# Transformer block: two FFN halves around latent attention and gated convolution

A Trainium2 kernel in raw Bass for eight cores, and a series of changes to it. Each change is traced through the code, then its result is given.

The program steps through feed-forward and mixer stages over eight groups of 512 tokens per core, in the order that `stage_order` gives. PE does the matmuls into eight PSUM banks, ACT and DVE evacuate them and compute norms, softmax and gates, Pool loads weight pieces into the column ring `ring`, and SP moves activations between HBM and `xres`. Side work for the next stage is cut into small functions and placed in numbered slots of the current stage. The class `FW` records readers and writers of each `Dep` in one program order, and each engine's list gets semaphore waits for the events it depends on. Every wait on a compute engine names an event already emitted, and each DMA counts 16 on its semaphore.

## The inputs

The reference program's inputs, by name, type and shape, before any split over the cores:

~~~text
x: float32 [16, 2048, 1024]
positions: int32 [16, 2048]
ffn1_norm: float32 [1024]
ffn1_w_gate: float32 [1024, 2816]
ffn1_w_up: float32 [1024, 2816]
ffn1_w_down: float32 [2816, 1024]
mix_norm: float32 [1024]
w_in: float32 [1024, 5792]
gate_bias: float32 [2048]
q_a_norm: float32 [384]
w_uq: float32 [384, 768]
kv_a_norm: float32 [256]
w_uk: float32 [256, 512]
w_uv: float32 [256, 512]
q_head_norm: float32 [96]
k_head_norm: float32 [96]
w_proj_attn: float32 [512, 1024]
conv_w: float32 [3, 1024]
w_proj_conv: float32 [1024, 1024]
w_out: float32 [1024, 1024]
ffn2_norm: float32 [1024]
ffn2_w_gate: float32 [1024, 2816]
ffn2_w_up: float32 [1024, 2816]
ffn2_w_down: float32 [2816, 1024]
~~~

## The kernel

This version passes the check below. Parts that the changes do not touch are left out, as marked.

~~~python
import math
import numpy as np
import concourse.bass as bass
import concourse.mybir as mybir
from concourse.bass_utils import run_bass_kernel_spmd
F32 = mybir.dt.float32
BF16 = mybir.dt.bfloat16
I32 = mybir.dt.int32
AF = mybir.ActivationFunctionType
ALU = mybir.AluOpType
AX = mybir.AxisListType
NCORES = 8
S = 2048
D = 1024
DFF = 2816
NH = 8
DQK = 96
QL = 384
KVL = 256
TOK = 4096
G = 512
TPG = G // 128
NG = TOK // G
GPS = S // G
NTILE = TOK // 128
NFC = DFF // 128
EPS = 1e-6
NSLOT = 4
SLOTF = 5632
SM_SHIFT = math.sqrt(96.0)
KR = [(0, 4), (4, 11), (11, 22)]
NDELAY = 2
P_G1, P_GM, P_G2 = 0, 8, 16
P_GQ, P_GKV = 24, 27
P_GQH, P_GKH = 29, 125
P_GB = 221
P_CW = 237
P_INVF = 261
P_ID = 277
P_TRI = 405
P_GQC = 533
P_GKC = 534
NPAR = 535
class Dep:
    __slots__ = ("name", "w", "r", "excl")
    def __init__(self, name="", excl=False):
        self.name = name
        self.w = {}
        self.r = {}
        self.excl = excl
class Eng:
    def __init__(self, name):
        self.name = name
        self.sem = None
        self.count = 0
        self.ops = []
        self.known = {}
class FW:
    def __init__(self, nc):
        self.nc = nc
        self.sems = {}
        self.E = {k: Eng(k) for k in ("pe", "act", "dve", "pool", "sp")}
        for k, e in self.E.items():
            if k != "sp":
                e.sem = self.new_sem("e_" + k)
        self.dma_vals = {}
        self.nwaits = 0
        self.nops = 0
    def new_sem(self, name):
        self.sems[name] = self.nc.alloc_semaphore(name)
        return name
    def new_dma_sem(self, name):
        k = self.new_sem("d_" + name)
        self.dma_vals[k] = 0
        return k
    def _collect(self, eng, reads, writes):
        deps = {}
        def add(semk, val):
            if deps.get(semk, 0) < val:
                deps[semk] = val
# ... lines 81 to 99 left out
    def _emit_waits(self, eng, deps):
        for semk, val in deps.items():
            if eng.known.get(semk, 0) >= val:
                continue
            for e2 in self.E.values():
                if e2.sem == semk:
                    assert val <= e2.count, f"wait on unsignaled event {semk} {val}>{e2.count}"
            eng.known[semk] = val
            h = self.sems[semk]
            eng.ops.append(lambda e, h=h, val=val: e.wait_ge(h, val))
            self.nwaits += 1
    @staticmethod
    def _flat(lst):
        out = []
        for d in lst:
            if isinstance(d, (list, tuple)):
                out.extend(FW._flat(d))
            else:
                out.append(d)
        return out
    def op(self, engname, fn, reads=(), writes=(), signal=True):
        eng = self.E[engname]
        reads = self._flat(reads)
        writes = self._flat(writes)
        self._emit_waits(eng, self._collect(eng, reads, writes))
        self.nops += 1
        if signal:
            eng.count += 1
            val = eng.count
            h = self.sems[eng.sem]
            eng.ops.append(lambda e, fn=fn, h=h: fn(e).then_inc(h, 1))
        else:
            val = eng.count + 1
            eng.ops.append(lambda e, fn=fn: fn(e))
        ev = (val, eng.name)
        for d in writes:
            d.w = {eng.sem: ev}
            d.r = {}
        for d in reads:
            if any(d is w_ for w_ in writes):
                continue
            d.r[eng.sem] = ev
        return ev
    def dma(self, issuer, semk, fns, reads=(), writes=()):
        eng = self.E[issuer]
        reads = self._flat(reads)
        writes = self._flat(writes)
        self._emit_waits(eng, self._collect(eng, reads, writes))
        h = self.sems[semk]
        for fn in fns:
            self.dma_vals[semk] += 16
            eng.ops.append(lambda e, fn=fn, h=h: fn(e).then_inc(h, 16))
        ev = (self.dma_vals[semk], "dma:" + semk)
        for d in writes:
            d.w = {semk: ev}
            d.r = {}
        for d in reads:
            if any(d is w_ for w_ in writes):
                continue
            d.r[semk] = ev
        return ev
    def wait(self, engname, reads):
        eng = self.E[engname]
        self._emit_waits(eng, self._collect(eng, self._flat(reads), ()))
    def final_wait(self, engname, semks):
        eng = self.E[engname]
        for semk in semks:
            h = self.sems[semk]
            v = self.dma_vals[semk]
            if v > 0:
                eng.ops.append(lambda e, h=h, v=v: e.wait_ge(h, v))
    def replay(self):
        with self.nc.Block() as block:
            @block.tensor
            def _(e):
                for f in self.E["pe"].ops:
                    f(e)
            @block.scalar
            def _(e):
                for f in self.E["act"].ops:
                    f(e)
            @block.vector
            def _(e):
                for f in self.E["dve"].ops:
                    f(e)
            @block.gpsimd
            def _(e):
                for f in self.E["pool"].ops:
                    f(e)
            @block.sync
            def _(e):
                for f in self.E["sp"].ops:
                    f(e)
FFN_GU = 2 * 8 * 128
FFN_D = NFC * 128
RING = 14336
UQKV = 3 * 768 + 2 * 1024
NWS = 16
def piece_sizes():
# ... lines 199 to 212 left out
    return sz
def stage_order(ng):
    st = [("f1", 0)]
    if ng > 1:
        st.append(("f1", 1))
    for g in range(ng):
        st.append(("mx", g))
        if g >= 1 and g + 1 < ng:
            st.append(("f1", g + 1))
        st.append(("f2", g))
    return st
def pack_weights(inp):
    f32 = np.float32
    def kt(w):
        K, N = w.shape
        return w.reshape(K // 128, 128, N).transpose(1, 0, 2)
# ... lines 229 to 259 left out
    sz = piece_sizes()
    for n, F in sz.items():
        assert pieces[n].shape[1] == F, (n, pieces[n].shape, F)
    return np.ascontiguousarray(np.concatenate([pieces[n] for n in sz], axis=1), dtype=f32)
def pack_params(inp):
    f32 = np.float32
    par = np.zeros((128, NPAR), f32)
    def col(v, n):
        return np.asarray(v, f32).reshape(n, 128).T
    par[:, P_G1:P_G1 + 8] = col(inp["ffn1_norm"], 8)
    par[:, P_GM:P_GM + 8] = col(inp["mix_norm"], 8)
    par[:, P_G2:P_G2 + 8] = col(inp["ffn2_norm"], 8)
# ... lines 272 to 288 left out
def build_program(ng=NG, order=None):
    recording = order is None
    order = [] if recording else order
    nc = bass.Bass("TRN2", target_bir_lowering=False)
    sizes = piece_sizes()
    offs = {}
    o = 0
    for n, F in sizes.items():
        offs[n] = o
        o += F
    WTOT = o
    x_d = nc.dram_tensor("x", [NG, 128, 8, G], F32, kind="ExternalInput").ap()
    pos_d = nc.dram_tensor("pos", [128, NTILE], I32, kind="ExternalInput").ap()
    par_d = nc.dram_tensor("par", [128, NPAR], F32, kind="ExternalInput").ap()
    ws_d = nc.dram_tensor("ws", [128, WTOT], F32, kind="ExternalInput").ap()
    out_d = nc.dram_tensor("out", [NG, 128, 8, G], F32, kind="ExternalOutput").ap()
    fw = FW(nc)
    sb = nc.alloc_sbuf_tensor
    op = fw.op
    par = sb("par_sb", [128, NPAR], F32)
    d_parg = Dep("parg")
    d_par = [Dep("par"), d_parg]
    pos_t = sb("pos_sb", [128, NTILE], I32)
    d_pos = Dep("pos")
    identb = sb("identb", [128, 128], BF16)
    d_id = Dep("id")
    trib = sb("trib", [128, 128], BF16)
    d_tri = Dep("tri")
    sinT = sb("sinT", [128, NTILE, 16], F32)
    cosT = sb("cosT", [128, NTILE, 16], F32)
    d_sin, d_cos = Dep("sin"), Dep("cos")
    negM = sb("negM", [128, 1], F32)
    d_negM = Dep("negM")
# ... lines 322 to 326 left out
    d_x = [[Dep(f"x{i}_{c}") for c in range(8)] for i in range(2)]
    hTb = [sb(f"hT{i}", [128, 8, G], BF16) for i in range(2)]
    d_hTb = [[Dep(f"hT{i}_{c}") for c in range(8)] for i in range(2)]
    actT = sb("actT", [128, NFC, G], BF16)
    d_act = [Dep(f"act{c}") for c in range(NFC)]
    KT = sb("KT", [128, NH, S], BF16)
    d_KT = [Dep(f"KT{t}") for t in range(S // 128)]
    Vc = sb("Vc", [128, S // 128, NH, 65], BF16)
    d_V = [Dep(f"V{t}") for t in range(S // 128)]
    QT = sb("QT", [128, NH, G], BF16)
    d_QT = [Dep(f"QT{t}") for t in range(TPG)]
    attn_tok = sb("attn_tok", [128, TPG, 512], BF16)
    d_atok = [Dep(f"atok{t}") for t in range(TPG)]
    attnT = sb("attnT", [128, 4, G], BF16)
    d_attnT = [Dep(f"attnT{t}") for t in range(TPG)]
    convT = sb("convT", [128, 8, G], BF16)
    d_conv = [Dep(f"conv{c}") for c in range(8)]
    mrgT = QT
    d_mrg = [Dep(f"mrg{c}") for c in range(8)]
    carry = sb("carry", [128, 8, 2], F32)
    d_carry = [Dep(f"carry{c}") for c in range(8)]
    ring = sb("ring", [128, RING], BF16)
    s_w = [fw.new_dma_sem(f"w{i}") for i in range(NWS)]
    uqkv = sb("uqkv", [128, UQKV], BF16)
    d_uqkv = Dep("uqkv")
    wqv = uqkv[:, 0:2304].rearrange("p (k n) -> p k n", k=3)
    wkv = uqkv[:, 2304:4352].rearrange("p (k n) -> p k n", k=2)
    sqb = [sb(f"sq{i}", [128, G], F32) for i in range(2)]
    d_sq = [Dep(f"sq{i}") for i in range(2)]
    onesB = sb("onesB", [128, 128], BF16)
    d_onesB = Dep("onesB")
    accs = [sb(f"acc{i}", [128, G], F32) for i in range(2)]
    d_accs = [Dep(f"acc{i}") for i in range(2)]
    sqv = [t[:].bitcast(BF16) for t in sqb]
    acc3 = [sqv[0][:, 0:512], sqv[0][:, 512:1024], sqv[1][:, 0:512]]
    d_acc3 = [d_sq[0], d_sq[0], d_sq[1]]
# ... lines 363 to 387 left out
    def act_view(c0, nch, dtype, n):
        ap = actT[:, c0:c0 + nch, :].rearrange("p a b -> p (a b)")
        if dtype == F32:
            ap = ap.bitcast(F32)
        return ap[:, 0:n], [d_act[c] for c in range(c0, c0 + nch)]
    conv_f = convT[:].rearrange("p a b -> p (a b)")
    SQ = conv_f[:, 0:3072].bitcast(F32).rearrange("p (h d) -> p h d", h=16)
# ... lines 395 to 407 left out
    for i in range(4):
        a_, d_ = act_view(18 + i, 1, BF16, 512)
        pt.append(a_)
        d_pt.append(d_)
    rec = sb("rec", [128, 4], F32)
    d_rec = Dep("rec")
    units = [act_view(2 * u, 2, F32, 512) for u in range(8)]
    xcs = [units[0][0], units[1][0]]
    d_xcs = [units[0][1], units[1][1]]
    zb = [units[2][0], units[3][0]]
    d_zb = [units[2][1], units[3][1]]
    ubv = [act_view(8 + 3 * i, 3, F32, 514) for i in range(2)]
    ub = [u[0] for u in ubv]
    d_ub = [u[1] for u in ubv]
    sa = [units[0][0], units[1][0]]
    d_sa = [units[0][1], units[1][1]]
# ... lines 424 to 439 left out
    banks = [nc.alloc_psum_tensor(f"bank{i}", [128, 512], F32) for i in range(8)]
    d_bank = [Dep(f"bank{i}", excl=True) for i in range(8)]
    ALLB = tuple(range(8))
    def psum(pool=ALLB):
        i = pools.get(pool, 0)
        pools[pool] = i + 1
        i = pool[i % len(pool)]
        return banks[i], d_bank[i]
    def bview(bank):
        return bank[:].bitcast(BF16).rearrange("p (a b) -> p a b", a=8)
    s_set = fw.new_dma_sem("set")
    s_uq = fw.new_dma_sem("uq")
    s_xin = [[fw.new_dma_sem(f"xin{i}_{c}") for c in range(8)] for i in range(2)]
    s_xout = [[fw.new_dma_sem(f"xout{i}_{c}") for c in range(8)] for i in range(2)]
    ws = {"next": 0, "use": 0, "head": 0, "live": [], "old": [], "held": []}
    wdep = {}
    def w_fill(limit=None):
        while ws["next"] < (len(order) if limit is None else limit):
            i = ws["next"]
            F = sizes[order[i]]
            off = ws["head"]
            if off + F > RING:
                off = 0
            for (a, b, j) in ws["live"]:
                if a < off + F and off < b:
                    return
            if i >= NWS and any(j <= i - NWS for (_, _, j) in ws["live"]):
                return
            kill = [e for e in ws["old"] if e[0] < off + F and off < e[1]]
            ws["old"] = [e for e in ws["old"] if not (e[0] < off + F and off < e[1])]
            extra = [wdep[j] for (_, _, j) in kill]
            if i >= NWS:
                extra.append(wdep[i - NWS])
            d = Dep(f"wp{i}")
            wdep[i] = d
            wo_ = offs[order[i]]
            fw.dma("pool", s_w[i % NWS],
                   [lambda e, off=off, wo_=wo_, F=F: e.dma_start(out=ring[:, off:off + F], in_=ws_d[:, wo_:wo_ + F])],
                   writes=[d] + extra)
            ws["live"].append((off, off + F, i))
            ws["next"] += 1
            ws["head"] = off + F
    def w_release(i):
        for e in ws["live"]:
            if e[2] == i:
                ws["live"].remove(e)
                ws["old"].append(e)
                return
    def w_get(name, keep=()):
        if recording:
            order.append(name)
            return ring[:, 0:sizes[name]], Dep("none")
        i = ws["use"]
        ws["use"] += 1
        assert order[i] == name, (order[i], name)
        for (hn, hi) in list(ws["held"]):
            if hn not in keep:
                w_release(hi)
                ws["held"].remove((hn, hi))
        w_fill()
        assert i in wdep, ("weight piece not issued", name)
        ws["held"].append((name, i))
        off = [e[0] for e in ws["live"] if e[2] == i][0]
        return ring[:, off:off + sizes[name]], wdep[i]
    def rsqrt_small(dst, d_dst, src, d_src, n, mul):
        ra = n_ra[:, 0:n]
        op("act", lambda e: e.activation(out=ra, in_=src, func=AF.Ln, scale=mul, bias=epsT[:]),
           reads=[d_src, d_epsT], writes=[d_nra])
        op("act", lambda e: e.activation(out=dst, in_=ra, func=AF.Exp, scale=-0.5), reads=[d_nra], writes=[d_dst])
    def norm_sq(xb, c, ai=0):
        dst, d_dst = (accs[ai], d_accs[ai]) if c == 0 else (sqb[c % 2], d_sq[c % 2])
        op("act", lambda e: e.activation(out=dst[:], in_=xres[xb][:, c, :], func=AF.Square),
           reads=[d_x[xb][c]], writes=[d_dst])
    def norm_add(c, ai=0):
        acc, d_acc = accs[ai], d_accs[ai]
        b = c % 2
        op("dve", lambda e: e.tensor_tensor(out=acc[:], in0=acc[:], in1=sqb[b][:], op=ALU.add),
           reads=[d_acc, d_sq[b]], writes=[d_acc])
    def norm_stat(xb, c, ai=0):
        norm_sq(xb, c, ai)
        if c > 0:
            norm_add(c, ai)
    def gain_only(xb, hb, gcol, c, eng, d_g):
        g_ = par[:, gcol + c:gcol + c + 1]
        if eng == "act":
            op("act", lambda e: e.activation(out=hTb[hb][:, c, :], in_=xres[xb][:, c, :], func=AF.Copy, scale=g_),
               reads=[d_x[xb][c], d_g], writes=[d_hTb[hb][c]])
        else:
            op("dve", lambda e: e.tensor_scalar(out=hTb[hb][:, c, :], in0=xres[xb][:, c, :], scalar1=g_, scalar2=None, op0=ALU.mult),
               reads=[d_x[xb][c], d_g], writes=[d_hTb[hb][c]])
    def ln_table():
        op("act", lambda e: e.activation(out=n_ra[:, 0:1], in_=epsT[:], func=AF.Ln), reads=[d_epsT], writes=[d_nra])
    def rms_of(pb, dpb):
        op("act", lambda e: e.activation(out=rbc[:], in_=pb[:], func=AF.Ln, bias=epsT[:]),
           reads=[dpb, d_epsT], writes=[d_rbc])
        op("act", lambda e: e.activation(out=rbc[:], in_=rbc[:], func=AF.Exp, scale=-0.5),
           reads=[d_rbc], writes=[d_rbc])
    def norm_direct(pb, dpb):
        op("pe", lambda e: e.matmul(pb[:], lhsT=onesD[:], rhs=accs[0][:], start=True, stop=False),
           reads=[d_ones, d_accs[0]], writes=[dpb], signal=False)
        op("pe", lambda e: e.matmul(pb[:], lhsT=onesD[:], rhs=sqb[1][:], start=False, stop=True),
           reads=[d_ones, d_sq[1]], writes=[dpb])
        rms_of(pb, dpb)
    def norm_finish(pool):
        pb, dpb = psum(pool)
        for i in range(3):
            op("pe", lambda e, i=i: e.matmul(pb[:], lhsT=onesB[:], rhs=acc3[i], start=(i == 0), stop=(i == 2)),
               reads=[d_onesB, d_acc3[i]], writes=[dpb], signal=(i == 2))
        rms_of(pb, dpb)
    def norm_split(ai=0, parts=None):
        acc, d_acc = accs[ai], d_accs[ai]
        p3, d3 = (acc3, d_acc3) if parts is None else parts
        op("dve", lambda e: e.tensor_copy(out=p3[0], in_=acc[:]), reads=[d_acc], writes=[d3[0]])
        op("dve", lambda e: e.tensor_tensor(out=acc[:], in0=acc[:], in1=p3[0], op=ALU.subtract),
           reads=[d_acc, d3[0]], writes=[d_acc])
        op("dve", lambda e: e.tensor_copy(out=p3[1], in_=acc[:]), reads=[d_acc], writes=[d3[1]])
        op("dve", lambda e: e.tensor_tensor(out=p3[2], in0=acc[:], in1=p3[1], op=ALU.subtract),
           reads=[d_acc, d3[1]], writes=[d3[2]])
# ... lines 558 to 562 left out
    d_KTn = d_KT[8:12]
    def norm_apply(xb, hb, gcol, c):
        dst, d_dst = (hN, [d_hN[c]] + (d_KTn if c == 0 else [])) if hb is None else (hTb[hb], [d_hTb[hb][c]])
        op("dve", lambda e: e.scalar_tensor_tensor(out=dst[:, c, :], in0=xres[xb][:, c, :],
                                                    scalar=par[:, gcol + c:gcol + c + 1], in1=rbc[:],
                                                    op0=ALU.mult, op1=ALU.mult),
           reads=[d_x[xb][c], d_rbc, d_par], writes=d_dst)
    FB, AB = (0, 1, 2, 3), (4, 5, 6, 7)
    def ffn(xb, hb, f, sched, stats_after=False, tail_store=None, cold=None):
        hT, d_hT = hTb[hb], d_hTb[hb]
        def gu_mm(parts, ks, h_, d_h, last=()):
            for k in ks:
                for (a_, wv, dw, pb, dpb) in parts:
                    op("pe", lambda e, k=k, a_=a_, wv=wv, pb=pb: e.matmul(pb[:], lhsT=wv[:, a_, k, :], rhs=h_[:, k, :],
                                                                          start=(k == 0), stop=(k == 7)),
                       reads=[dw, d_h[k], last if k == 7 else ()], writes=[dpb], signal=(k == 7))
        def gu_ev(c, bg, dbg, bu, dbu):
            b = c % 2
            op("act", lambda e: e.activation(out=sg[b][:], in_=bg[:], func=AF.Silu), reads=[dbg], writes=[d_sg[b]])
            op("dve", lambda e: e.tensor_tensor(out=actT[:, c, :], in0=sg[b][:], in1=bu[:], op=ALU.mult),
               reads=[d_sg[b], dbu], writes=[d_act[c]])
            for t in sched.get(c, ()):
                t()
        def scaled_ev(c, part, bg, dbg, bu, dbu):
            b = c % 2
            if part != 1:
                op("dve", lambda e: e.tensor_tensor(out=sg[b][:], in0=bg[:], in1=rbc[:], op=ALU.mult),
                   reads=[dbg, d_rbc], writes=[d_sg[b]])
                op("act", lambda e: e.activation(out=sg[b][:], in_=sg[b][:], func=AF.Silu), reads=[d_sg[b]], writes=[d_sg[b]])
                op("dve", lambda e: e.tensor_tensor(out=sqb[b][:], in0=bu[:], in1=rbc[:], op=ALU.mult),
                   reads=[dbu, d_rbc], writes=[d_sq[b]])
            if part != 0:
                op("dve", lambda e: e.tensor_tensor(out=actT[:, c, :], in0=sg[b][:], in1=sqb[b][:], op=ALU.mult),
                   reads=[d_sg[b], d_sq[b]], writes=[d_act[c]])
        def parts_of(c, bks=None, keep=()):
            wt, dw = w_get(f"{f}gu{c}", keep=keep)
            wv = wt.rearrange("p (a k m) -> p a k m", a=2, k=8)
            return [(a_, wv, dw) + (psum(FB) if bks is None else (banks[bks[a_]], d_bank[bks[a_]])) for a_ in range(2)]
# ... lines 601 to 655 left out
    def latents(hb, g):
# ... lines 657 to 659 left out
        ST = {}
# ... lines 661 to 679 left out
        def lat_stat():
            ps, dps = psum((6,))
            ST["ss"] = (ps, dps)
            for n in range(8):
                p3, d3 = (acc3, d_acc3) if n < 4 else (acc3k, d_acc3k)
                tt = n % 4
                for i in range(3):
                    op("pe", lambda e, n=n, i=i, p3=p3, tt=tt: e.matmul(ps[:, n:n + 1], lhsT=p3[i][:, tt * 128:(tt + 1) * 128],
                                                                        rhs=onecB[:], start=(n == 0 and i == 0), stop=(n == 7 and i == 2),
                                                                        skip_group_check=True),
                       reads=[d3[i], d_onecB], writes=[dps], signal=(n == 7 and i == 2))
        def kr_pe():
            wt, dw = w_get("kr")
            wv = wt.rearrange("p (k m) -> p k m", k=8)
            pl, dpl = psum((7,))
            for tt in range(TPG):
                for k in range(8):
                    op("pe", lambda e, k=k, tt=tt: e.matmul(pl[:, tt * 32:(tt + 1) * 32], lhsT=hT[:, k, tt * 128:(tt + 1) * 128],
                                                            rhs=wv[:, k, :], start=(k == 0), stop=(k == 7)),
                       reads=[dw, d_hT[k]], writes=[dpl], signal=(tt == TPG - 1 and k == 7))
            op("dve", lambda e: e.tensor_copy(out=krf[:], in_=pl[:, 0:128].rearrange("p (t d) -> p t d", t=TPG)),
               reads=[dpl], writes=[d_krf])
# ... lines 702 to 745 left out
        def t_stat(tt):
            op("dve", lambda e: e.tensor_reduce(out=ssh[:, 0:16], in_=SQ[:], axis=AX.X, op=ALU.add), reads=[d_SQ], writes=[d_ssh])
            rsqrt_small(rh[:, 0:16], d_rh, ssh[:, 0:16], d_ssh, 16, 1.0 / DQK)
# ... lines 749 to 780 left out
        def t_tr(tt):
            st = gi * TPG + tt
            tsl = slice(tt * 128, (tt + 1) * 128)
            tq, d_tq = psum(AB)
            tk, d_tk = psum(AB)
            tqv, tkv = bview(tq), bview(tk)
            for h in range(NH):
# ... lines 788 to 792 left out
            op("dve", lambda e: e.tensor_scalar(out=QT[0:96, :, tsl], in0=tqv[0:96, :, :],
                                                 scalar1=par[0:96, P_GQC:P_GQC + 1], scalar2=None, op0=ALU.mult),
               reads=[d_tq, d_par], writes=[d_QT[tt]])
            op("act", lambda e: e.activation(out=KT[0:96, :, st * 128:(st + 1) * 128], in_=tkv[0:96, :, :], func=AF.Copy,
                                              scale=par[0:96, P_GKC:P_GKC + 1]),
               reads=[d_tk, d_par], writes=[d_KT[st]])
        return lat_pe, lat_stat, kr_pe, lat_fin, t_mm, t_stat, t_q, t_k, t_tr
    def latent_sched(xb, hb, g, norm):
        lat_pe, lat_stat, kr_pe, lat_fin, t_mm, t_stat, t_q, t_k, t_tr = latents(hb, g)
        L = lambda f, *a: (lambda: f(*a))
        sc = {4: [L(lat_pe, 0), L(lat_pe, 1)],
              5: [L(lat_pe, 2), L(lat_pe, 3)],
              6: [L(lat_pe, 4), L(kr_pe), L(norm_split, 0)],
              7: [L(norm_split, 1, (acc3k, d_acc3k))],
              8: [lat_stat, lat_fin]}
        if norm:
            sc[0] = [L(norm_split, 1)]
            sc[1] = [L(norm_finish, (4, 5))]
            sc[2] = [L(norm_apply, xb, hb, P_GM, c) for c in range(5)]
            sc[3] = [L(norm_apply, xb, hb, P_GM, c) for c in range(5, 8)]
        for tt in range(TPG):
            s0 = 9 + 5 * tt
            for i, f in ((0, t_mm), (1, t_stat), (2, t_q), (3, t_k)):
                sc.setdefault(s0 + i, []).append(L(f, tt))
            sc.setdefault(s0 + 5, []).append(L(t_tr, tt))
        return sc
    def rope(dst1, dst2, t1, t2, cosb, sinb, tmp, d_tmp, reads, writes, eng="dve"):
        a, b_, c_, d_ = tmp
        da, db, dc, dd = d_tmp
        op(eng, lambda e: e.tensor_tensor(out=a, in0=t1, in1=cosb, op=ALU.mult), reads=reads, writes=[da])
        op(eng, lambda e: e.tensor_tensor(out=b_, in0=t2, in1=sinb, op=ALU.mult), reads=reads, writes=[db])
        op(eng, lambda e: e.tensor_tensor(out=c_, in0=t1, in1=sinb, op=ALU.mult), reads=reads, writes=[dc])
        op(eng, lambda e: e.tensor_tensor(out=d_, in0=t2, in1=cosb, op=ALU.mult), reads=reads, writes=[dd])
        op(eng, lambda e: e.tensor_tensor(out=dst1, in0=a, in1=b_, op=ALU.subtract), reads=[da, db], writes=writes)
        op(eng, lambda e: e.tensor_tensor(out=dst2, in0=c_, in1=d_, op=ALU.add), reads=[dc, dd], writes=writes)
    SB_, OB_, CB_ = (0, 1, 2), (3, 4), (5, 6, 7)
    def mixer(xb, hb, g, side_m4):
        gi = g % GPS
        hT, d_hT = hTb[hb], d_hTb[hb]
        dq = []
        def conv_stream():
            for u in range(24):
                c, i_ = u // 3, u % 3
                b = c % 2
                if i_ == 0:
                    wt, dw = w_get(f"conv{c}")
                    wv = wt.rearrange("p (k i m) -> p k i m", k=8, i=3)
                    cb = []
                if i_ == 1:
                    while dq:
                        dq.pop(0)()
                cb.append(psum(CB_))
                pb_, dpb_ = cb[i_]
                wi = (0, 2, 1)[i_]
                for k in range(8):
                    op("pe", lambda e, k=k, wv=wv, pb_=pb_, wi=wi: e.matmul(pb_[:], lhsT=wv[:, k, wi, :], rhs=hT[:, k, :],
                                                                           start=(k == 0), stop=(k == 7)),
                       reads=[dw, d_hT[k]], writes=[dpb_], signal=(k == 7))
                    if k == 7 and i_ == 0:
                        op("dve", lambda e, b=b, pb_=pb_: e.tensor_copy(out=xcs[b][:], in_=pb_[:]), reads=[dpb_], writes=[d_xcs[b]])
                    elif k == 7 and i_ == 1:
                        conv_gate(c, b, cb)
                    elif k == 7 and i_ == 2:
                        dq.append(lambda c=c, b=b, pb_=pb_, dpb_=dpb_: op("dve", lambda e: e.tensor_tensor(
                            out=convT[:, c, :], in0=pb_[:], in1=zb[b][:], op=ALU.mult), reads=[dpb_, d_zb[b]], writes=[d_conv[c]]))
                    yield
        def conv_gate(c, b, cb):
            pg, dpg = cb[1]
            cw0 = P_CW + c * 3
            if gi == 0:
                op("dve", lambda e: e.memset(ub[b][:, 0:2], 0.0), writes=[d_ub[b]])
            else:
                op("dve", lambda e: e.tensor_copy(out=ub[b][:, 0:2], in_=carry[:, c, :]), reads=[d_carry[c]], writes=[d_ub[b]])
            op("dve", lambda e: e.tensor_tensor(out=ub[b][:, 2:514], in0=pg[:], in1=xcs[b][:], op=ALU.mult),
               reads=[dpg, d_xcs[b]], writes=[d_ub[b]])
            dq.append(lambda: op("dve", lambda e: e.tensor_copy(out=carry[:, c, :], in_=ub[b][:, 512:514]),
                                 reads=[d_ub[b]], writes=[d_carry[c]]))
            dq.append(lambda: op("dve", lambda e: e.tensor_scalar(out=zb[b][:], in0=ub[b][:, 0:512],
                                                                   scalar1=par[:, cw0:cw0 + 1], scalar2=None, op0=ALU.mult),
                                 reads=[d_ub[b], d_par], writes=[d_zb[b]]))
            for k_ in (1, 2):
                dq.append(lambda k_=k_: op("dve", lambda e: e.scalar_tensor_tensor(
                    out=zb[b][:], in0=ub[b][:, k_:k_ + 512], scalar=par[:, cw0 + k_:cw0 + k_ + 1], in1=zb[b][:],
                    op0=ALU.mult, op1=ALU.add), reads=[d_ub[b], d_par, d_zb[b]], writes=[d_zb[b]]))
        qb = gi
        nkt = 4 * qb + 4
        sc = 1.0 / math.sqrt(DQK)
        steps = [(h, kt) for h in range(NH) for kt in range(nkt)]
        st_state = {}
        def emit_S(si):
            h, kt = steps[si]
            jmin = max(0, kt - 4 * qb)
            c0 = jmin * 128
            n = 512 - c0
            ps, dps = psum(SB_)
            op("pe", lambda e: e.matmul(ps[:, 0:n], lhsT=KT[0:96, h, kt * 128:(kt + 1) * 128], rhs=QT[0:96, h, c0:512],
                                        start=True, stop=True),
               reads=[d_KT[kt]] + d_QT[jmin:], writes=[dps])
            pb = si % 4
            op("act", lambda e: e.activation(out=pt[pb][:, 0:n], in_=ps[:, 0:n], func=AF.Exp, scale=sc, bias=negM[:]),
               reads=[dps, d_negM], writes=[d_pt[pb]])
            if kt >= 4 * qb:
# ... lines 895 to 897 left out
        LOOK = 3
        nxt = 0
        i_ = pools.get(AB, 0)
        free = [AB[(i_ + n) % 4] for n in range(2)]
        pools[CB_] = [n for n in range(3) if CB_[n] in free][0]
        conv = conv_stream()
        cm = 0
        ns = len(steps)
        for si, (h, kt) in enumerate(steps):
            if si == 0:
                while cm < 5:
# ... lines 909 to 912 left out
                nxt = 3
            while cm < 192 and (cm < 12 or cm * (ns - 3) < si * 192):
                next(conv)
                cm += 1
# ... lines 917 to 941 left out
        def attn_tr():
            for j in range(TPG):
                tb_, d_tb = psum(ALLB)
                tv = bview(tb_)
                for fc in range(4):
                    op("pe", lambda e, j=j, fc=fc, tv=tv: e.transpose(out=tv[:, fc, :], in_=attn_tok[:, j, fc * 128:(fc + 1) * 128],
                                                                     identity=identb[:]),
                       reads=[d_atok[j], d_id], writes=[d_tb], signal=(fc == 3))
                op("act", lambda e, j=j, tv=tv: e.activation(out=attnT[:, :, j * 128:(j + 1) * 128], in_=tv[:, 0:4, :], func=AF.Copy),
                   reads=[d_tb], writes=[d_attnT[j]])
        pools[ALLB] = 0
        for c in range(8):
# ... lines 954 to 988 left out
            op("dve", lambda e, b=b, c=c: e.tensor_tensor(out=mrgT[:, c, :], in0=m1[b][:], in1=m2[b][:], op=ALU.add),
               reads=[d_m1[b], d_m2[b]], writes=[d_mrg[c]] + (d_QT if c == 0 else []))
            for t in side_m4.get(c, ()):
                t()
        def wo_mm(c, ks, wv, dw, po, dpo):
            for k in ks:
                op("pe", lambda e, k=k: e.matmul(po[:], lhsT=wv[:, k, :], rhs=mrgT[:, k, :], start=(k == 0), stop=(k == 7)),
                   reads=[dw, d_mrg[k]] + (d_QT if c == 7 and k == 7 else []), writes=[dpo], signal=(k == 7))
        def wo_ev(c, po, dpo):
            op("dve", lambda e: e.tensor_tensor(out=xres[xb][:, c, :], in0=po[:], in1=xres[xb][:, c, :], op=ALU.add),
               reads=[dpo, d_x[xb][c]], writes=[d_x[xb][c]])
            for t in side_m4.get(8 + c, ()):
                t()
        WB = (4, 5, 6, 7, 0, 1, 6, 0)
# ... lines 1003 to 1013 left out
            wv = wt.rearrange("p (k m) -> p k m", k=8)
            po, dpo = banks[WB[c]], d_bank[WB[c]]
            wo_mm(c, range(8), wv, dw, po, dpo)
            wo_ev(c, po, dpo)
        pools[FB] = 1
    def load_x(g, c):
        xb = g % 2
        fw.dma("sp", s_xin[xb][c], [lambda e: e.dma_start(out=xres[xb][:, c, :], in_=x_d[g, :, c, :])], writes=[d_x[xb][c]])
    def store_x(g, c):
        xb = g % 2
        fw.dma("sp", s_xout[xb][c], [lambda e: e.dma_start(out=out_d[g, :, c, :], in_=xres[xb][:, c, :])], reads=[d_x[xb][c]])
    s_parg = fw.new_dma_sem("parg")
    load_x(0, 0)
    fw.dma("sp", s_parg, [lambda e: e.dma_start(out=par[:, 0:P_GQH], in_=par_d[:, 0:P_GQH])], writes=[d_parg])
    for c in range(1, 8):
        load_x(0, c)
    fw.dma("sp", s_set, [lambda e: e.dma_start(out=par[:, P_GQH:NPAR], in_=par_d[:, P_GQH:NPAR]),
                         lambda e: e.dma_start(out=pos_t[:], in_=pos_d[:, :])], writes=[d_par[0], d_pos])
    op("dve", lambda e: e.memset(hTb[1][:, 0, :], 0.0), writes=[d_hTb[1][0]])
    op("dve", lambda e: e.memset(epsT[:], EPS), writes=[d_epsT])
    op("dve", lambda e: e.memset(onesD[:], 1.0 / D), writes=[d_ones])
    op("dve", lambda e: e.memset(onesB[:], 1.0 / D), writes=[d_onesB])
    op("dve", lambda e: e.memset(onecB[:], 1.0), writes=[d_onecB])
    op("dve", lambda e: e.memset(Vc[:, :, :, 64:65], 1.0), writes=d_V)
    for i in range(20):
        op("pe", lambda e: e.matmul(banks[7][:], lhsT=hTb[1][:, 0, 0:128], rhs=hTb[1][:, 0, :], start=True, stop=True),
           reads=[d_hTb[1][0]], writes=[d_bank[7]])
    if not recording:
        w_fill(1)
        fw.wait("pool", [d_x[0][2]])
        w_fill(2)
        fw.wait("pool", [d_x[0][6]])
        w_fill()
    ln_table()
    for c in range(8):
        gain_only(0, 0, P_G1, c, "dve" if c % 2 else "act", d_parg)
        norm_sq(0, c)
        if 1 < c:
            norm_add(c - 1)
    op("dve", lambda e: e.tensor_copy(out=identb[:], in_=par[:, P_ID:P_ID + 128]), reads=[d_par], writes=[d_id])
    op("dve", lambda e: e.tensor_copy(out=trib[:], in_=par[:, P_TRI:P_TRI + 128]), reads=[d_par], writes=[d_tri])
    op("dve", lambda e: e.memset(negM[:], -SM_SHIFT), writes=[d_negM])
    op("dve", lambda e: e.tensor_copy(out=posf[:], in_=pos_t[:]), reads=[d_pos], writes=[d_posf])
    TWO_PI = 2.0 * math.pi
    C1 = 6.28125
    C2 = TWO_PI - C1
    def angles():
        op("dve", lambda e: e.tensor_tensor(out=tA[:], in0=posf[:, :, None].broadcast_to([128, NTILE, 16]),
                                             in1=par[:, None, P_INVF:P_INVF + 16].broadcast_to([128, NTILE, 16]), op=ALU.mult),
           reads=[d_posf, d_par], writes=d_tA)
    def reduce_angle(shift):
        op("dve", lambda e: e.tensor_scalar(out=tB[:], in0=tA[:], scalar1=shift, scalar2=None, op0=ALU.add),
           reads=d_tA, writes=d_tB)
# ... lines 1067 to 1073 left out
        op("dve", lambda e: e.tensor_scalar(out=tB[:], in0=tB[:], scalar1=-3.1415925, scalar2=3.1415925, op0=ALU.max, op1=ALU.min),
           reads=d_tB, writes=d_tB)
    def sine(dst, d_dst):
        op("act", lambda e: e.activation(out=dst[:], in_=tB[:], func=AF.Sin), reads=d_tB, writes=[d_dst])
    def load_uqkv():
        fw.dma("pool", s_uq, [lambda e: e.dma_start(out=uqkv[:], in_=ws_d[:, offs["uqkv"]:offs["uqkv"] + UQKV])],
               writes=[d_uqkv])
    def merged(*ds):
        out = {}
        for d in ds:
            for k, v in d.items():
                out.setdefault(k, []).extend(v)
        return out
    L = lambda f, *a: (lambda: f(*a))
    stages = stage_order(ng)
    hb_of = {st: i % 2 for i, st in enumerate(stages)}
    if ng > 1:
        hb_of[("mx", 1)] = 2
    def plain_norm(xb, hb, gcol, stats):
        sc = {}
        n = 0
        if stats:
            for c in range(8):
                sc[c // 2] = sc.get(c // 2, []) + [L(norm_stat, xb, c)]
            n = 4
        sc[n] = sc.get(n, []) + [norm_split]
        sc[n + 1] = [L(norm_finish, AB)]
        for c in range(8):
            sc[n + 2 + c // 2] = sc.get(n + 2 + c // 2, []) + [L(norm_apply, xb, hb, gcol, c)]
        return sc
    for i, (kind, g) in enumerate(stages):
        xb = g % 2
        hb = hb_of[(kind, g)]
        nk, ng_ = stages[i + 1] if i + 1 < len(stages) else (None, None)
        if nk is not None:
            nhb = hb_of[(nk, ng_)]
        if kind == "mx":
            if nk == "f1":
                sm_ = plain_norm(ng_ % 2, nhb, P_G1, True)
            else:
                sm_ = {}
                for c in range(8):
                    sm_[8 + c] = [L(gain_only, xb, nhb, P_G2, c, "act", d_par), L(norm_sq, xb, c)]
                    if c > 1:
                        sm_[8 + c].append(L(norm_add, c - 1))
                sm_[15].append(ln_table)
                if g + 1 < ng:
                    sm_[0] = [L(norm_split, 1)]
                    sm_[1] = [L(norm_finish, AB)]
                    for c in range(8):
                        sm_.setdefault(2 + c // 2, []).append(L(norm_apply, (g + 1) % 2, 2, P_GM, c))
            mixer(xb, hb, g, sm_)
            continue
        if nk == "mx" and kind == "f1" and ng_ == g:
            sched = {}
        elif nk == "mx":
            sched = latent_sched(ng_ % 2, nhb, ng_, stages[i - 1] != ("mx", g))
        elif nk == "f2":
            sched = plain_norm(ng_ % 2, nhb, P_G2, True)
        elif nk == "f1":
            sched = plain_norm(ng_ % 2, nhb, P_G1, True)
        else:
            sched = {}
        cold = (P_G1, 8) if i == 0 else (P_G2, 4) if kind == "f2" and stages[i - 1] == ("mx", g) else None
        if i == 0:
            if ng > 1:
                nsched = {10 + n: t for n, t in sched.items()}
                for c in range(8):
                    def lx(c=c):
                        fw.wait("sp", [d_act[1 + c]])
                        load_x(1, c)
                    nsched[1 + c] = nsched.get(1 + c, []) + [lx]
                sched = nsched
            for n, t in ((8, angles), (9, L(reduce_angle, 0.0)), (11, L(sine, sinT, d_sin)),
                         (12, L(reduce_angle, 0.5 * math.pi)), (14, L(sine, cosT, d_cos)), (12, load_uqkv)):
                sched[n] = sched.get(n, []) + [t]
        if kind == "f1":
            ffn(xb, hb, "f1", sched, stats_after=True, cold=cold)
        else:
            def tail(c, g=g):
                store_x(g, c)
                if c == 7 and g + 2 < ng:
                    for c_ in range(8):
                        load_x(g + 2, c_)
            ffn(xb, hb, "f2", sched, tail_store=tail, cold=cold)
    if recording:
        return order
    fw.final_wait("sp", [s for l in s_xout for s in l])
    assert ws["use"] == len(order)
    fw.replay()
    return nc, WTOT, fw
_CACHE = {}
def kernel(**inputs):
    x = np.asarray(inputs["x"], np.float32)
    positions = np.asarray(inputs["positions"], np.int32)
    if "nc" not in _CACHE:
        _CACHE["nc"] = build_program(order=build_program())
    nc, WTOT, fw = _CACHE["nc"]
    ws = pack_weights(inputs)
    assert ws.shape == (128, WTOT), (ws.shape, WTOT)
    par = pack_params(inputs)
    in_maps = []
    for c in range(NCORES):
        xc = x[2 * c:2 * c + 2].reshape(NG, G, 8, 128).transpose(0, 3, 2, 1)
        pc = np.ascontiguousarray(positions[2 * c:2 * c + 2].reshape(NTILE, 128).T)
        in_maps.append({"x": np.ascontiguousarray(xc), "pos": pc, "par": par, "ws": ws})
    res = run_bass_kernel_spmd(nc, in_maps, core_ids=list(range(NCORES)))
    out = np.stack([np.asarray(r["out"], np.float32).transpose(0, 3, 2, 1).reshape(2, S, D) for r in res.results], axis=0)
    return out.reshape(16, S, D)
~~~

## The check

Each version is built for the chip and then run in the instruction-level simulator with its race detector on. The run must end, and the outputs must be finite and agree with the reference within bounds. A version can fail by a data race (a PSUM bank conflict among them), a semaphore race, a deadlock, NaN or inf, wrong values, a read of memory that it has not written, or a refusal by the build. The simulator fills memory that was never written with NaN and refuses most reads of bytes that still belong to an earlier tile.

## Change 1, to the kernel above

This one passes the check and is taken as given; some later changes start from it.

~~~diff
--- before.py
+++ after.py
@@ -1119,7 +1119,7 @@
                 sm_[15].append(ln_table)
                 if g + 1 < ng:
                     sm_[0] = [L(norm_split, 1)]
-                    sm_[1] = [L(norm_finish, AB)]
+                    sm_[1] = [L(norm_finish, (0,))]
                     for c in range(8):
                         sm_.setdefault(2 + c // 2, []).append(L(norm_apply, (g + 1) % 2, 2, P_GM, c))
             mixer(xb, hb, g, sm_)
@@ -1137,15 +1137,15 @@
         cold = (P_G1, 8) if i == 0 else (P_G2, 4) if kind == "f2" and stages[i - 1] == ("mx", g) else None
         if i == 0:
             if ng > 1:
-                nsched = {10 + n: t for n, t in sched.items()}
+                nsched = {16 + n: t for n, t in sched.items()}
                 for c in range(8):
                     def lx(c=c):
-                        fw.wait("sp", [d_act[1 + c]])
+                        fw.wait("sp", [d_act[4 + 3 * c // 2]])
                         load_x(1, c)
-                    nsched[1 + c] = nsched.get(1 + c, []) + [lx]
+                    nsched[4 + 3 * c // 2] = nsched.get(4 + 3 * c // 2, []) + [lx]
                 sched = nsched
             for n, t in ((8, angles), (9, L(reduce_angle, 0.0)), (11, L(sine, sinT, d_sin)),
-                         (12, L(reduce_angle, 0.5 * math.pi)), (14, L(sine, cosT, d_cos)), (12, load_uqkv)):
+                         (12, L(reduce_angle, 0.5 * math.pi)), (14, L(sine, cosT, d_cos)), (26, load_uqkv)):
                 sched[n] = sched.get(n, []) + [t]
         if kind == "f1":
             ffn(xb, hb, "f1", sched, stats_after=True, cold=cold)
~~~

## Change 2, on top of change 1

~~~diff
--- before.py
+++ after.py
@@ -849,7 +849,11 @@
                                                                            start=(k == 0), stop=(k == 7)),
                        reads=[dw, d_hT[k]], writes=[dpb_], signal=(k == 7))
                     if k == 7 and i_ == 0:
-                        op("dve", lambda e, b=b, pb_=pb_: e.tensor_copy(out=xcs[b][:], in_=pb_[:]), reads=[dpb_], writes=[d_xcs[b]])
+                        if gi <= 1:
+                            op("act", lambda e, b=b, pb_=pb_: e.activation(out=xcs[b][:], in_=pb_[:], func=AF.Copy),
+                               reads=[dpb_], writes=[d_xcs[b]])
+                        else:
+                            op("dve", lambda e, b=b, pb_=pb_: e.tensor_copy(out=xcs[b][:], in_=pb_[:]), reads=[dpb_], writes=[d_xcs[b]])
                     elif k == 7 and i_ == 1:
                         conv_gate(c, b, cb)
                     elif k == 7 and i_ == 2:
~~~

The change makes ACT instead of DVE copy the first conv product from PSUM into xcs when gi is at most 1. Two things are to be checked: whether conv_gate's multiply on DVE waits for the ACT write of xcs[b], and whether that write waits for the earlier readers of xcs[b], with ACT, PE and DVE never waiting on each other in a circle.

`xcs[b]` carries `d_xcs[b]`, which is `d_act[0:2]` or `d_act[2:4]`. The new ACT op lists it in `writes`, so each of those Deps holds ACT's signalled event. `conv_gate` then emits the DVE multiply `in0=pg[:], in1=xcs[b][:]` with `reads=[dpg, d_xcs[b]]`, and that op receives a wait on ACT's semaphore. The product itself is read under `dpb_`, whose last matmul signals at k equal to 7, so ACT copies a finished bank of 512 fp32 values.

The same `b` returns two chunks later. By then the Deps in `d_xcs[b]` hold the DVE multiply of the earlier chunk as a reader, and ACT's next write waits for it. Reads of `actT` by the preceding feed-forward are recorded on the same `d_act` entries, so the first write is ordered too.

All ops are emitted in one program order, and `assert val <= e2.count` admits only waits for events already emitted. Every wait therefore points backwards in that order while each engine follows its own list, so ACT, PE and DVE cannot close a circle. `AF.Copy` into an fp32 view keeps the values that the DVE copy gave, and both branches fill the same 512 columns.

Verdict: it passes the check.

Result: the version passed the check.

## Change 3, on top of change 1

~~~diff
--- before.py
+++ after.py
@@ -1119,7 +1119,7 @@
                 sm_[15].append(ln_table)
                 if g + 1 < ng:
                     sm_[0] = [L(norm_split, 1)]
-                    sm_[1] = [L(norm_finish, (0,))]
+                    sm_[1] = [L(norm_finish, AB)]
                     for c in range(8):
                         sm_.setdefault(2 + c // 2, []).append(L(norm_apply, (g + 1) % 2, 2, P_GM, c))
             mixer(xb, hb, g, sm_)
~~~

The change returns the norm_finish that the mixer runs before an f2 stage from bank 0 to the AB pool of banks 4 to 7. Two things are to be checked: whether the bank that psum(AB) returns holds no unread or unfinished mixer result at that moment, and whether later users of AB, whose rotation this shifts, still get banks that are free.

This `norm_finish` belongs to the mixer whose next stage is f2 with `g + 1 < ng`, so it is issued once, in mx 0, at side slot 1. Slot 1 follows the add into `mrgT[:, 1, :]`, which reads `m1[b]` and `m2[b]` under SBUF Deps, so chunk 1's products have already been taken out of PSUM. Banks 4 to 7 are used again by `wo_mm` through `WB`, but that function is defined and called after this loop. `psum(AB)` returns the bank with its Dep, the three matmuls accumulate in it, and `rms_of` reads it before the call returns.

The call raises `pools[AB]` by one. A later `norm_finish` takes one bank and consumes it in the same call, and `t_tr` takes two and reads both before it returns, so their correctness does not rest on the starting residue. The next mixer reads the counter itself: `free` is the next two banks of AB, and `CB_` starts at the first of 5, 6, 7 in it. For residues 0 to 3 these pairs are 4 and 5, 5 and 6, 6 and 7, 7 and 4, each holding a member of `CB_`. Matmul writes to a rotated bank wait on its Dep.

Verdict: it passes the check.

Result: the version passed the check.

## Change 4, on top of change 2

~~~diff
--- before.py
+++ after.py
@@ -301,6 +301,7 @@
     pos_d = nc.dram_tensor("pos", [128, NTILE], I32, kind="ExternalInput").ap()
     par_d = nc.dram_tensor("par", [128, NPAR], F32, kind="ExternalInput").ap()
     ws_d = nc.dram_tensor("ws", [128, WTOT], F32, kind="ExternalInput").ap()
+    scr_d = nc.dram_tensor("wscr", [128, WTOT], BF16, kind="Internal").ap()
     out_d = nc.dram_tensor("out", [NG, 128, 8, G], F32, kind="ExternalOutput").ap()
     fw = FW(nc)
     sb = nc.alloc_sbuf_tensor
@@ -451,6 +452,16 @@
     s_uq = fw.new_dma_sem("uq")
     s_xin = [[fw.new_dma_sem(f"xin{i}_{c}") for c in range(8)] for i in range(2)]
     s_xout = [[fw.new_dma_sem(f"xout{i}_{c}") for c in range(8)] for i in range(2)]
+    copy_at = {n: (0, 1, 1, 2)[i % 4] for i, n in enumerate(sizes)}
+    seen = {}
+    occ = []
+    for n in order:
+        occ.append(seen.get(n, 0))
+        seen[n] = occ[-1] + 1
+    s_cp = [fw.new_dma_sem(f"cp{i}") for i in range(8)]
+    d_cp = [Dep(f"cp{i}") for i in range(8)]
+    d_scr = {n: Dep("scr_" + n) for n in sizes}
+    ncp = [0]
     ws = {"next": 0, "use": 0, "head": 0, "live": [], "old": [], "held": []}
     wdep = {}
     def w_fill(limit=None):
@@ -473,9 +484,14 @@
             d = Dep(f"wp{i}")
             wdep[i] = d
             wo_ = offs[order[i]]
-            fw.dma("pool", s_w[i % NWS],
-                   [lambda e, off=off, wo_=wo_, F=F: e.dma_start(out=ring[:, off:off + F], in_=ws_d[:, wo_:wo_ + F])],
-                   writes=[d] + extra)
+            if occ[i] > copy_at[order[i]]:
+                fw.dma("sp", s_w[i % NWS],
+                       [lambda e, off=off, wo_=wo_, F=F: e.dma_start(out=ring[:, off:off + F], in_=scr_d[:, wo_:wo_ + F])],
+                       reads=[d_scr[order[i]]], writes=[d] + extra)
+            else:
+                fw.dma("pool", s_w[i % NWS],
+                       [lambda e, off=off, wo_=wo_, F=F: e.dma_start(out=ring[:, off:off + F], in_=ws_d[:, wo_:wo_ + F])],
+                       writes=[d] + extra)
             ws["live"].append((off, off + F, i))
             ws["next"] += 1
             ws["head"] = off + F
@@ -500,6 +516,12 @@
         assert i in wdep, ("weight piece not issued", name)
         ws["held"].append((name, i))
         off = [e[0] for e in ws["live"] if e[2] == i][0]
+        if occ[i] == copy_at[name] and seen[name] > occ[i] + 1:
+            k = ncp[0] % 8
+            ncp[0] += 1
+            wo_, F = offs[name], sizes[name]
+            fw.dma("sp", s_cp[k], [lambda e: e.dma_start(out=scr_d[:, wo_:wo_ + F], in_=ring[:, off:off + F])],
+                   reads=[wdep[i]], writes=[d_scr[name], d_cp[k]])
         return ring[:, off:off + sizes[name]], wdep[i]
     def rsqrt_small(dst, d_dst, src, d_src, n, mul):
         ra = n_ra[:, 0:n]
@@ -826,7 +848,7 @@
         op(eng, lambda e: e.tensor_tensor(out=dst1, in0=a, in1=b_, op=ALU.subtract), reads=[da, db], writes=writes)
         op(eng, lambda e: e.tensor_tensor(out=dst2, in0=c_, in1=d_, op=ALU.add), reads=[dc, dd], writes=writes)
     SB_, OB_, CB_ = (0, 1, 2), (3, 4), (5, 6, 7)
-    def mixer(xb, hb, g, side_m4):
+    def mixer(xb, hb, g, side_m4, gload):
         gi = g % GPS
         hT, d_hT = hTb[hb], d_hTb[hb]
         dq = []
@@ -836,6 +858,8 @@
                 b = c % 2
                 if i_ == 0:
                     wt, dw = w_get(f"conv{c}")
+                    if gload is not None:
+                        load_x(gload, c)
                     wv = wt.rearrange("p (k i m) -> p k i m", k=8, i=3)
                     cb = []
                 if i_ == 1:
@@ -871,9 +895,13 @@
                reads=[dpg, d_xcs[b]], writes=[d_ub[b]])
             dq.append(lambda: op("dve", lambda e: e.tensor_copy(out=carry[:, c, :], in_=ub[b][:, 512:514]),
                                  reads=[d_ub[b]], writes=[d_carry[c]]))
-            dq.append(lambda: op("dve", lambda e: e.tensor_scalar(out=zb[b][:], in0=ub[b][:, 0:512],
-                                                                   scalar1=par[:, cw0:cw0 + 1], scalar2=None, op0=ALU.mult),
-                                 reads=[d_ub[b], d_par], writes=[d_zb[b]]))
+            if gi == 0:
+                op("act", lambda e: e.activation(out=zb[b][:], in_=ub[b][:, 0:512], func=AF.Copy, scale=par[:, cw0:cw0 + 1]),
+                   reads=[d_ub[b], d_par], writes=[d_zb[b]])
+            else:
+                dq.append(lambda: op("dve", lambda e: e.tensor_scalar(out=zb[b][:], in0=ub[b][:, 0:512],
+                                                                       scalar1=par[:, cw0:cw0 + 1], scalar2=None, op0=ALU.mult),
+                                     reads=[d_ub[b], d_par], writes=[d_zb[b]]))
             for k_ in (1, 2):
                 dq.append(lambda k_=k_: op("dve", lambda e: e.scalar_tensor_tensor(
                     out=zb[b][:], in0=ub[b][:, k_:k_ + 512], scalar=par[:, cw0 + k_:cw0 + k_ + 1], in1=zb[b][:],
@@ -1093,7 +1121,7 @@
     hb_of = {st: i % 2 for i, st in enumerate(stages)}
     if ng > 1:
         hb_of[("mx", 1)] = 2
-    def plain_norm(xb, hb, gcol, stats):
+    def plain_norm(xb, hb, gcol, stats, pool=AB):
         sc = {}
         n = 0
         if stats:
@@ -1101,7 +1129,7 @@
                 sc[c // 2] = sc.get(c // 2, []) + [L(norm_stat, xb, c)]
             n = 4
         sc[n] = sc.get(n, []) + [norm_split]
-        sc[n + 1] = [L(norm_finish, AB)]
+        sc[n + 1] = [L(norm_finish, pool)]
         for c in range(8):
             sc[n + 2 + c // 2] = sc.get(n + 2 + c // 2, []) + [L(norm_apply, xb, hb, gcol, c)]
         return sc
@@ -1113,7 +1141,7 @@
             nhb = hb_of[(nk, ng_)]
         if kind == "mx":
             if nk == "f1":
-                sm_ = plain_norm(ng_ % 2, nhb, P_G1, True)
+                sm_ = plain_norm(ng_ % 2, nhb, P_G1, True, (0,))
             else:
                 sm_ = {}
                 for c in range(8):
@@ -1126,7 +1154,7 @@
                     sm_[1] = [L(norm_finish, (0,))]
                     for c in range(8):
                         sm_.setdefault(2 + c // 2, []).append(L(norm_apply, (g + 1) % 2, 2, P_GM, c))
-            mixer(xb, hb, g, sm_)
+            mixer(xb, hb, g, sm_, g + 1 if 1 <= g and g + 1 < ng else None)
             continue
         if nk == "mx" and kind == "f1" and ng_ == g:
             sched = {}
@@ -1156,13 +1184,10 @@
         else:
             def tail(c, g=g):
                 store_x(g, c)
-                if c == 7 and g + 2 < ng:
-                    for c_ in range(8):
-                        load_x(g + 2, c_)
             ffn(xb, hb, "f2", sched, tail_store=tail, cold=cold)
     if recording:
         return order
-    fw.final_wait("sp", [s for l in s_xout for s in l])
+    fw.final_wait("sp", [s for l in s_xout + [s_cp] for s in l])
     assert ws["use"] == len(order)
     fw.replay()
     return nc, WTOT, fw
~~~

The change stores weight pieces to scr_d and reloads later uses through SP, moves load_x into the mixer, and shifts some zb work to ACT. Two things are to be checked: whether every read of scr_d is issued after, and waits for, the copy that fills that piece, and whether each load_x into xres waits for the store and last readers of the group it replaces.

A reload has `occ[i] > copy_at` and lists `d_scr[order[i]]`. `w_fill` stops while any live piece is at or below i - 16, and two uses of a name are at least 22 pieces apart, so the filling copy was issued in an earlier `w_get` and is waited for. `load_x(gload, c)` in mixer g replaces group g - 1, whose f2 stage and `store_x` came earlier. Its write of `d_x` waits for both.

The ring write itself is the break. Seven pieces of 2048 fill 14336 columns, so f1gu20, piece 20, lies at 12288 to 14336 and f1gu21 at 0. Eight FFN_D pieces of 2816 follow at 2048, 4864, 7680, 10496, 0, 2816, 5632 and 8448, and piece 30, the second f1gu0, starts at 11264.

Piece 25 at 10496 removes all of piece 20 from `ws["old"]`, and piece 29 removes all of piece 25, though each overlaps only part. The waits for their readers stand on Pool. Piece 30, reloaded on SP, finds `kill` empty and adds only `wdep[14]`. SP thus writes ring columns that PE's gate chunk 20 reads with nothing ordering the two: a data race.

Verdict: it fails with a data race.

Result: the version failed with a data race.

~~~text
RaceCondition: Single-core race (core 0)
WRITE(ring) without proper synchronization with prior op READ(ring) which is PE instruction #343, but this WRITE is only synchronized with PE instructions through #342. The current op is SDMA packets on HWDGE queue of SP (qSPDynamicHW) engines 0,1,2,3,4,5,6,7,8,9,10,11,12,13,14,15 (#26 on engine 0).
Prior Instruction I-460 :  PE Matmult out=[dt.float32@bank1_set:[[512, 128], [1, 512]]] in=[dt.bfloat16@KT_set+1024:[[16384, 128], [1, 512]], dt.bfloat16@ring_set+12288:[[14336, 128], [1, 128]]] start_tensor_calc=True stop_tensor_calc=False tile_size=(128, 128) tile_position=(0, 0) 
[cut]
~~~
